# A change to a kernel

A Trainium2 kernel in raw Bass. Each change is traced through the code before it is run; then its result is given, and at the end why.

## The inputs

From the reference program:

~~~python
D_MODEL = 1024
BATCH = 1
SEQ = 256
DEPTH = 2
N_MIXERS = 4
PLE_DIM = 256
ALPHA = (2 * DEPTH) ** 0.25
BETA_INIT = (8 * DEPTH) ** -0.25
LN_EPS = 1e-5
GM_CHUNK = 128
GM_WIDTH = 2 * D_MODEL
GM_GROUPS = 8
FOX_HEADS = 16
FOX_HEAD_DIM = D_MODEL // FOX_HEADS
FOX_BLOCK = 128
GDN_HEADS = 8
GDN_DK = 128
GDN_DV = 128
GDN_CONV = 4
GDN_CHUNK = 64
SSD_INNER = 2 * D_MODEL
SSD_HEAD_DIM = 64
SSD_HEADS = SSD_INNER // SSD_HEAD_DIM
SSD_GROUPS = 4
SSD_STATE = 128
SSD_CONV = 4
SSD_CHUNK = 64
D_FF = 3584
N_EXPERTS = 8
TOP_K = 2
N_LAYERS_PER_MIXER = tuple((DEPTH - m + N_MIXERS - 1) // N_MIXERS for m in range(N_MIXERS))
N_DENSE = (DEPTH + 1) // 2
N_MOE = DEPTH // 2
kernel_name = "hybrid_interleaved_gmlp_fox_gdn_ssd_moe"
~~~

The reference program's inputs, by name, type and shape:

~~~text
x: float32 [1, 256, 1024]
p: float32 [2, 1, 256, 256]
ln_g: float32 [2, 2, 1024]
ln_b: float32 [2, 2, 1024]
gm_w_in: float32 [1, 1024, 4096]
gm_b_in: float32 [1, 4096]
gm_ln_g: float32 [1, 2048]
gm_ln_b: float32 [1, 2048]
gm_w_s: float32 [1, 8, 128, 128]
gm_b_s: float32 [1, 8, 128]
gm_w_out: float32 [1, 2048, 1024]
fox_w_in: float32 [1, 1024, 3088]
fox_b_f: float32 [1, 16]
fox_w_out: float32 [1, 1024, 1024]
gdn_w_in: float32 [0, 1024, 4112]
gdn_conv_w: float32 [0, 4, 3072]
gdn_a_log: float32 [0, 8]
gdn_dt_bias: float32 [0, 8]
gdn_norm_g: float32 [0, 128]
gdn_w_out: float32 [0, 1024, 1024]
ssd_w_in: float32 [0, 1024, 5152]
ssd_conv_w: float32 [0, 4, 3072]
ssd_conv_b: float32 [0, 3072]
ssd_dt_bias: float32 [0, 32]
ssd_a_log: float32 [0, 32]
ssd_d: float32 [0, 32]
ssd_norm_g: float32 [0, 2048]
ssd_w_out: float32 [0, 2048, 1024]
ffn_w_gate: float32 [1, 1024, 3584]
ffn_w_up: float32 [1, 1024, 3584]
ffn_w_down: float32 [1, 3584, 1024]
moe_w_router: float32 [1, 1024, 8]
moe_w_gate: float32 [1, 8, 1024, 3584]
moe_w_up: float32 [1, 8, 1024, 3584]
moe_w_down: float32 [1, 8, 3584, 1024]
ple_w_gate: float32 [2, 1024, 1024]
ple_b_gate: float32 [2, 1024]
ple_w_proj: float32 [2, 256, 1024]
~~~

## The kernel

This version passes the check below. Parts that the changes do not touch are left out, as marked.

~~~python
from contextlib import ExitStack
import concourse.bass as bass
from concourse import mybir
F32 = mybir.dt.float32
F32R = mybir.dt.float32r
BF16 = mybir.dt.bfloat16
I32 = mybir.dt.int32
ALU = mybir.AluOpType
ACT = mybir.ActivationFunctionType
AX = mybir.AxisListType.X
P = 128
W = 512
# ... lines 13 to 16 left out
CAP = 96
# ... lines 18 to 20 left out
LN_EPS = 1e-5
def build_trunk(nc, x, p, ln_g, ln_b, gm_w_in, gm_b_in, gm_ln_g, gm_ln_b, gm_w_s, gm_b_s, gm_w_out,
                fox_w_in, fox_b_f, fox_w_out, ffn_w_gate, ffn_w_up, ffn_w_down,
                moe_w_router, moe_w_gate, moe_w_up, moe_w_down, ple_w_gate, ple_b_gate, ple_w_proj, out):
    _, S, D = x.shape
    DEPTH = p.shape[0]
    PD = p.shape[3]
    T = S // P
# ... lines 29 to 33 left out
    DH = D // H
    FA = DH + 2
    F = ffn_w_down.shape[1]
    NE = moe_w_router.shape[2]
# ... lines 38 to 53 left out
    NPAN = F // PANEL
    QTR = PANEL // 4
# ... lines 56 to 60 left out
    ROUNDS = -(-S // CAP)
    NQ = CAP * 4
    assert N_RING % RING == 0 and F % PANEL == 0 and QTR == CH * G3 and RING * SLOT == (RAW + 2 * SPL + 2) * 4 * W
    assert ROUNDS * CAP >= S and CAP == 3 * G3
    BIG = NE - FEW
    assert CUT == 2 * G3
    def cut_to(e):
        return CUT if e >= BIG else CAP
    def first_row(e):
        return e * CAP if e < BIG else BIG * CAP + (e - BIG) * CUT
# ... lines 71 to 83 left out
    GX_BANK = (4, 6, 7, 3, 5, 1, 0, 4, 3, 5, 2, 3, 5, 2, 3, 5)
    AHEAD = 7
    XT_AT = (0, 2, 3, 4, 5, 6, 1, 7)
    EXPERTS_AT = (((0, 0, 1), (1, BIG, 1), (2, 1, 2)), ((0, 3, 3), (3, NE - 1, 1)))
    HALF_1 = 1
    def gate_banks(b):
        return (1, 4) if narrow(b) else (0, 1, 4)
    def up_banks(b):
        return (6, 7) if narrow(b) else (6, 7, 0)
    SEL_J = 0
    ADD_AT = {len(ORDER) - 1: (0, 1, 2, 3)}
    LAST_BANKS = (4, 6, 0, 1)
    GATE_BANKS = (2, 3, 5, 4)
    FIN_COLS = (0, 2, 4, 1, 3, 5)
    STEP_AFTER = {(3, 1): 0, (3, 2): 1, (3, 3): 2, (4, 0): 3, (4, 1): 4, (4, 2): 5, (4, 3): 6,
                  (5, 0): 7, (5, 1): 8, (5, 2): 9, (5, 3): 10}
    ROWS = BIG * CAP + FEW * CUT
    TABLE = ROUNDS * ROWS
    PIECES = ((0, 0, 2), (1, 0, 2), (2, 0, 2), (3, 0, 1), (3, 1, 1), (0, 2, 1), (1, 2, 1), (2, 2, 1), (3, 2, 1))
    GIN_ORDER = [*range(N_GIN // 2, N_GIN), *range(N_GIN // 2)]
    LINE = 512
    base = (nc.sbuf_base + LINE - 1) // LINE * LINE
    cursor = [base]
    def at(name, shape, dt, offset=None):
# ... lines 108 to 110 left out
        if offset is None:
# ... lines 112 to 128 left out
    par_b = keep("par_b", [P, 4, D])
# ... lines 130 to 140 left out
    every0, e_nxt = at("every0", [P, T, 4, CAP], F32R, nxt)
    sel, nxt = at("sel", [P, T, CAP], F32, nxt)
# ... lines 143 to 150 left out
    every1, e_nxt = at("every1", [P, T, 4, CAP], F32R, ple_b_at)
    assert e_nxt <= ple_b_at + 4 * D
    every = (every0, every1)
    ident = keep("ident", [P, P])
# ... lines 155 to 158 left out
    iota = keep("iota", [P, P])
# ... lines 160 to 174 left out
    stats = keep("stats", [P, T, 4, 6])
    mv = keep("mv", [P, T, 2])
    var = keep("var", [P, T])
# ... lines 178 to 216 left out
    slots = keep("slots", [P, T, ROUNDS * NE])
# ... lines 218 to 220 left out
    wcur = keep("wcur", [P, T])
# ... lines 222 to 231 left out
    acc, nxt = at("acc", [P, T, D], F32, ph)
# ... lines 233 to 269 left out
    ps = [nc.alloc_psum_tensor(f"ps{i}", [P, W], F32) for i in range(8)]
# ... lines 271 to 273 left out
    streams = [dict(hi=sem(f"hi_split{i}"), lo=sem(f"lo_split{i}"), used=sem(f"used{i}"),
                    tp=sem(f"tp_filled{i}"), tp_hi=sem(f"tp_hi{i}"), tp_lo=sem(f"tp_lo{i}"),
                    var=sem(f"ln_var{i}"), std=sem(f"ln_std{i}"), h=sem(f"h_ready{i}"),
# ... lines 277 to 350 left out
    st_copied = sem("st_copied")
# ... lines 352 to 358 left out
    y_copied = sem("y_copied")
# ... lines 360 to 364 left out
    rows_added = sem("rows_added")
# ... lines 366 to 369 left out
    last_full = sem("last_full")
# ... lines 371 to 373 left out
    dve_step2 = sem("dve_step2")
# ... lines 375 to 386 left out
    NB = NE * NPAN
# ... lines 388 to 536 left out
    def _(pool):
        step = [0]
        def seq(ins):
            step[0] += 1
            ins.then_inc(const_step, 1)
            pool.wait_ge(const_step, step[0])
# ... lines 543 to 545 left out
        seq(pool.affine_select(out=ident[:, :], in_=ident[:, :], compare_op=ALU.not_equal, fill=1.0, base=0,
                               pattern=[[-1, P]], channel_multiplier=1))
        seq(pool.memset(ones[:, :], 1.0))
        seq(pool.affine_select(out=upper[:, :], in_=ones[:, :], compare_op=ALU.is_ge, fill=0.0, base=0,
                               pattern=[[1, P]], channel_multiplier=-1))
        seq(pool.memset(mask_f[:, :], 0.0))
        seq(pool.affine_select(out=mask_f[:, :], in_=mask_f[:, :], compare_op=ALU.is_ge, fill=-1e30, base=0,
                               pattern=[[-1, P]], channel_multiplier=1))
# ... lines 554 to 565 left out
        pool.memset(short_by[:, BIG:NE], float(CAP - CUT)).then_inc(const_ready, 1)
# ... lines 567 to 603 left out
        def gather_rows(first, rows):
            for i in range(2 * T):
                if i == 3:
                    pool.wait_ge(rows_added, first + 1)
# ... lines 608 to 615 left out
        with pool.If(pool.value_load(cnt_i[0:1, 0:1], min_val=0, max_val=S + CAP - CUT) > CAP):
            pool.wait_ge(rows_ready, 2)
            for b in range(2):
                pool.wait_ge(y_stored[b], 32 * (4 * ROUNDS - b))
            gather_rows(2 * T, 1 + TABLE - CUT)
    @block.scalar
    def _(act):
# ... lines 623 to 646 left out
        def ln_sqrt(k, which=0, m=slice(None)):
            act.wait_ge(streams[which]["var"], k)
            nc.scalar.activation(std[:, m], var[:, m], ACT.Sqrt).then_inc(streams[which]["std"], 1)
# ... lines 650 to 697 left out
        for m in range(T):
            nc.scalar.mul(acc[:, m, :], h[:, m, :], ALPHA).then_inc(acc_init, 1)
# ... lines 700 to 782 left out
        def small_out(times, bank, n, tok=slice(0, S)):
# ... lines 784 to 789 left out
        def fin_out(i):
            act.wait_ge(s0["used"], G_FIN + 2 * i + 2)
            what, half = FIN_COLS[i] // 2, FIN_COLS[i] % 2
            for m in range(T):
                bank = ps[((i + 1) % 2 * 2 if i < 3 else 0) + m]
                if what < 2:
                    dst = (q_nat, k_nat)[what][:, m, half * (H // 2):(half + 1) * (H // 2), 0:DH]
                    src = bank[:, :].rearrange("p (h d) -> p h d", d=DH)
                    ins = nc.scalar.mul(dst, src, DH ** -0.5) if what == 0 else nc.scalar.copy(dst, src)
                else:
                    ins = nc.scalar.copy(v_nat[:, m, half * W:(half + 1) * W], bank[:, :])
                ins.then_inc(fin_copied, 1)
# ... lines 802 to 872 left out
        def store(e, ready, reuse, copied, row):
# ... lines 874 to 877 left out
            if e >= BIG:
                nc.scalar.copy(y_out[:, b, 0:W], ps[5][:, :]).then_inc(y_copied, 2)
                act.wait_ge(y_copied, copied)
# ... lines 881 to 884 left out
            nc.scalar.copy(y_out[:, b, 0:W], ps[2][:, :]).then_inc(y_copied, 1)
            nc.scalar.copy(y_out[:, b, W:W + 2 * P], ps[3][:, 0:2 * P]).then_inc(y_copied, 1)
            act.wait_ge(y_copied, copied)
            act.dma_start(table[bass.ds(row, CAP), 0:3 * 2 * P], y_out[0:CAP, b, :]).then_inc(y_stored[b], 16)
            act.dma_start(table[bass.ds(row, CAP), 3 * 2 * P:D].rearrange("(g p) n -> p g n", g=3),
                          y_out[CAP:P, b, :].rearrange("p (g n) -> p g n", g=3)).then_inc(y_stored[b], 16)
        def experts(r, blocks=range(NB)):
            used0, full0, store0, copy0, row0, hid0, gx0 = [0 if r is None else act.snap(r * n)
                                                            for n in (N_RING, 1, 32 * NE // 2, 2 * NE, ROWS, NB, 2 * KD)]
            for b in blocks:
# ... lines 895 to 904 left out
                if b == HALF_1 and r is None:
                    act.wait_ge(gx_full, 2 * KD)
                    for m in range(T):
                        nc.scalar.mul(acc[:, m, :], h[:, m, :], ALPHA).then_inc(acc_init, 1)
# ... lines 909 to 914 left out
                if (e, j) == (NE - 1, SEL_J + 1):
                    act.wait_ge(st_full, full0 + 1)
                    nc.scalar.copy(sel_t[0:CUT, :], ps[0][0:CUT, 0:S]).then_inc(st_copied, 1)
# ... lines 918 to 923 left out
        with act.If(most > CAP):
            experts(None, [NB - 1])
            act.wait_ge(rows_added, 2 * T)
# ... lines 927 to 936 left out
            act.wait_ge(rows_added, 2 * T)
            for m in range(T):
                nc.scalar.mul(acc[:, m, :], h[:, m, :], ALPHA).then_inc(acc_init, 1)
# ... lines 940 to 953 left out
    def _(dve):
        s0 = streams[0]
        step = [0, 0]
        def seq(ins, which=0):
            s = (dve_step, dve_step2)[which]
            step[which] += 1
            ins.then_inc(s, 1)
            dve.wait_ge(s, step[which])
# ... lines 962 to 966 left out
        def rest_at(gv, gs):
            dve.wait_ge(s0["hi"], gv + 1)
            nc.vector.tensor_tensor(split[:, gs % SPL, 1], raw[:, gs % RAW], split[:, gs % SPL, 0].bitcast(F32),
                                    ALU.subtract).then_inc(s0["lo"], 1)
        nt = [0, 0]
        def tp_lo(dst, hi, n=W, which=0):
# ... lines 973 to 975 left out
            nc.vector.tensor_tensor(dst, bank[:, 0:n].rearrange("p (c t) -> p c t", t=P), hi.bitcast(F32),
                                    ALU.subtract).then_inc(st["tp_lo"], 1)
# ... lines 978 to 982 left out
        def ln_var(n_stats, which=0):
            for m in range(T):
                seq(nc.vector.bn_aggr(mv[:, m, :], stats[:, m, 0:n_stats, :].rearrange("p a b -> p (a b)")), which)
            nc.vector.tensor_scalar(var[:, :], mv[:, :, 1], LN_EPS, None, ALU.add)\
                .then_inc(streams[which]["var"], 1)
        def ln_rstd(k, which=0, m=slice(None)):
            dve.wait_ge(streams[which]["std"], k)
            seq(nc.vector.reciprocal(rstd[:, m], std[:, m]), which)
            seq(nc.vector.tensor_tensor(nwt[:, m], rstd[:, m], rstd[:, m], ALU.mult), which)
            seq(nc.vector.tensor_tensor(nwt[:, m], nwt[:, m], var[:, m], ALU.mult), which)
            seq(nc.vector.tensor_scalar(nwt[:, m], nwt[:, m], -0.5, 1.5, ALU.mult, ALU.add), which)
            seq(nc.vector.tensor_tensor(rstd[:, m], rstd[:, m], nwt[:, m], ALU.mult), which)
        def centre(t, m, part, gain, which=0):
            return nc.vector.scalar_tensor_tensor(out=t[:, m, part], in0=t[:, m, part], scalar=mv[:, m, 0:1],
                                                  in1=gain, op0=ALU.subtract, op1=ALU.mult)
        def scale_bias(dst, t, m, part, bias):
            return nc.vector.scalar_tensor_tensor(out=dst[:, m, part], in0=t[:, m, part],
                                                  scalar=rstd[:, m:m + 1], in1=bias, op0=ALU.mult, op1=ALU.add)
        def acc_stats(m, half, which=0):
            seq(nc.vector.bn_stats(stats[:, m, half, :], acc[:, m, half * W:(half + 1) * W]), which)
        def norm(k, total, par, n, which=0, meanwhile=None):
            for m in range(T):
                total(m, 0)
                if m > 0 and which == 0:
                    stream_lo(0, m - 1, which)
                acc_stats(m, 0, which)
                if m > 0 and which == 0:
                    stream_lo(1, m - 1, which)
                total(m, 1)
                acc_stats(m, 1, which)
                if m == T - 1 and meanwhile is not None:
                    meanwhile(0)
                seq(nc.vector.bn_aggr(mv[:, m, :], stats[:, m, 0:2, :].rearrange("p a b -> p (a b)")), which)
                nc.vector.tensor_scalar(var[:, m:m + 1], mv[:, m, 1:2], LN_EPS, None, ALU.add)\
                    .then_inc(streams[which]["var"], 1)
                if m == T - 1 and meanwhile is not None:
                    meanwhile(1)
                for half in range(2):
                    part = slice(half * W, (half + 1) * W)
                    seq(centre(acc, m, part, par[:, 2 * n, part]), which)
                    if half == 0:
                        ln_rstd((0 if which else 1 + (k - 1) * T) + m + 1, which, slice(m, m + 1))
                    scale_bias(h, acc, m, part, par[:, 2 * n + 1, part]).then_inc(streams[which]["h"], 1)
            if which == 0:
                for q in range(2):
                    stream_lo(q, T - 1, which)
# ... lines 1029 to 1040 left out
        def chunk_lo_of(half, c):
# ... lines 1042 to 1045 left out
            nc.vector.tensor_tensor(split[:, half, 1, c, :], raw[:, half, c, :], split[:, half, 0, c, :].bitcast(F32),
                                    ALU.subtract).then_inc(s0["lo"] if c == 3 else chunk_lo, 1)
# ... lines 1048 to 1061 left out
        def mix(q):
            dve.wait_ge(gm_gelu, N_GIN // 2 + q + 1)
            for m in range(T):
                dve.wait_ge(sv_full, q * T + m + 1)
                for k in range(2):
                    grp = 2 * q + k
                    part = u[:, m, grp * GC:(grp + 1) * GC]
                    nc.vector.scalar_tensor_tensor(out=part, in0=ps[4 + m][:, k * GC:(k + 1) * GC],
                                                   scalar=bs_t[:, grp:grp + 1], in1=part, op0=ALU.add,
                                                   op1=ALU.mult).then_inc(mixed, 1)
        for i in range(N_GIN):
# ... lines 1073 to 1102 left out
            for m, q in {5: [(0, 0)], 6: [(0, 1), (1, 0), (1, 1)]}.get(i, []):
                part = slice(q * D, (q + 1) * D)
                scale_bias(v, v, m, part, par_b[:, 2 + q, :]).then_inc(v_normed, 1)
# ... lines 1106 to 1129 left out
        def part_in(i, n0, gv, bank):
# ... lines 1131 to 1136 left out
            nc.vector.tensor_tensor(part, part, ps[bank][:, :], ALU.add).then_inc(part_added, 1)
# ... lines 1138 to 1193 left out
        for i in range(2):
            dve.wait_ge(s0["hi"] if i else down_hi, g + G_DENSE if i else 1)
            nc.vector.tensor_tensor(split[:, ss, 1, 2 * i:2 * i + 2, :],
                                    raw[:, (g + G_DENSE - 1) % RAW, 2 * i:2 * i + 2, :],
                                    split[:, ss, 0, 2 * i:2 * i + 2, :].bitcast(F32), ALU.subtract)\
                .then_inc(s0["lo"] if i else down_lo, 1)
        rest_lo(G_PLE)
        def ple(g0, pp, last):
            st = streams[0]
            for nb in range(2):
# ... lines 1204 to 1207 left out
                part = slice(nb * W, (nb + 1) * W)
                dve.wait_ge(st["used"], g0 + 2 + 2 * nb)
                for m in range(T):
                    nc.vector.tensor_tensor(sig[:, m, part], ps[2 * (1 - nb) + m][:, :], ple_b[:, 0, part], ALU.add)\
                        .then_inc(st["gb"], 1)
                for m in range(T):
                    dve.wait_ge(st["gs"], nb * T + m + 1)
                    seq(nc.vector.tensor_tensor(sig[:, m, part], sig[:, m, part], pp[:, m, part], ALU.mult))
                    nc.vector.tensor_tensor(h[:, m, part], h[:, m, part], sig[:, m, part], ALU.add)\
# ... lines 1217 to 1219 left out
        def gate_lo(n):
            dve.wait_ge(streams[1]["hi"], n + 1)
            nc.vector.tensor_tensor(split1[:, n, 1], raw[:, n], split1[:, n, 0].bitcast(F32), ALU.subtract)\
                .then_inc(streams[1]["lo"], 1)
        def last_ple():
            st = streams[1]
            gate_lo(0)
            for q in range(2):
                dve.wait_ge(st["tp_hi"], T + q + 1)
                nc.vector.tensor_tensor(stream_t(htl, q, 1), ps[6 + q][:, :].rearrange("p (c t) -> p c t", t=P),
                                        stream_t(hth, q, 1).bitcast(F32), ALU.subtract).then_inc(st["tp_lo"], 1)
            for m in range(T):
                for nb in range(2):
# ... lines 1233 to 1238 left out
                    for i in range(pieces):
                        part = slice(nb * W + i * n, nb * W + (i + 1) * n)
                        nc.vector.tensor_tensor(sig[:, m, part], ps[GATE_BANKS[2 * m + nb]][:, i * n:(i + 1) * n],
                                                ple_b[:, 1, part], ALU.add).then_inc(st["gb"], 1)
                    for i in range(pieces):
                        part = slice(nb * W + i * n, nb * W + (i + 1) * n)
                        dve.wait_ge(st["gs"], 2 * m + nb + i + 1)
                        seq(nc.vector.tensor_tensor(sig[:, m, part], sig[:, m, part], pp1[:, m, part], ALU.mult), 1)
                        nc.vector.tensor_tensor(h[:, m, part], h[:, m, part], sig[:, m, part], ALU.add)\
# ... lines 1248 to 1250 left out
        norm(2, last_part, ln0, 1, meanwhile=gate_rest)
# ... lines 1252 to 1254 left out
        nc.vector.tensor_tensor(wfl[:, :, :], wf[:, :, :], wfh[:, :, :].bitcast(F32), ALU.subtract)\
            .then_inc(small_split, 1)
        dve.wait_ge(small_split, 3)
        nc.vector.tensor_tensor(wrl[:, :, :], wr[:, :, :], wrh[:, :, :].bitcast(F32), ALU.subtract)\
            .then_inc(small_split, 1)
        def attend(s):
            if 0 <= s - 2 < H:
# ... lines 1262 to 1264 left out
                for m, (a, b) in enumerate(((0, P), (P, 3 * P))):
                    part = prob[:, hd % 3, a:b]
                    ins = nc.vector.tensor_scalar(part, part, rinv[:, hd % 3, m:m + 1], None, ALU.mult)
                ins.then_inc(at_norm, 1)
            if s >= 6 and s % 2 == 0:
                p = (s - 6) // 2
                dve.wait_ge(at_ohi, p + 1)
                nc.vector.tensor_tensor(o_chunk(p, 1), ps[5][:, 0:S], o_chunk(p, 0).bitcast(F32), ALU.subtract)\
# ... lines 1273 to 1285 left out
        for i in range(3):
            rest_lo(G_FIN + 2 * i + 2)
            if i == 2:
                dve.wait_ge(f_log, 1)
                nc.vector.tensor_tensor(z_f[:, :, :], z_f[:, :, :], a_f[:, :, :], ALU.subtract)\
                    .then_inc(f_logf, 1)
            rest_lo(G_FIN + 2 * i + 3)
            if i == 1:
                dve.wait_ge(f_full, 1)
                dve.wait_ge(bf_landed, 16)
                for m in range(T):
                    seq(nc.vector.tensor_tensor(z_f[:, m, :], ps[4][:, m * H:(m + 1) * H], bf_bc[:, :], ALU.add))
                nc.vector.scalar_tensor_tensor(out=a_f[:, :, :], in0=z_f[:, :, :], scalar=-1.0, in1=z_f[:, :, :],
                                               op0=ALU.mult, op1=ALU.max).then_inc(f_abs, 1)
# ... lines 1300 to 1302 left out
                nc.vector.tensor_scalar(a_f[:, :, :], a_f[:, :, :], 1.0, None, ALU.add).then_inc(f_abs, 1)
        dve.wait_ge(c_full, 1)
        for m in range(T):
# ... lines 1306 to 1308 left out
            nc.vector.tensor_scalar(k_nat[:, m, :, DH], c, -1.0, None, ALU.mult).then_inc(qk_ready, 1)
# ... lines 1310 to 1323 left out
        rest_lo(G_FOUT + 2)
        for m in range(T):
            tp_lo(ptl1[:, :, m * P:(m + 1) * P], pth1[:, :, m * P:(m + 1) * P], 2 * P)
        attend(H + 2)
        rest_lo(G_FOUT + 3)
        attend(H + 4)
        rest_lo(G_PROJ)
        dve.wait_ge(ln1_landed, 64)
# ... lines 1332 to 1338 stand in the diff
                for m in range(T):
                    ramp = iota[:, 0:CAP].rearrange("p (a s) -> p a s", a=1).broadcast_to([P, n, CAP])
                    slot = slots[:, m, at_e(e, n)].rearrange("p (e a) -> p e a", a=1).broadcast_to([P, n, CAP])
                    ins = nc.vector.tensor_tensor(every[half][:, m, a:a + n, :], ramp, slot, ALU.is_equal)
            ins.then_inc(every_ready, 1)
        def rest_x(first, m):
            dve.wait_ge(xh_ready, first + (m + 1))
            nc.vector.tensor_tensor(xl[:, m, :], h[:, m, :], xh[:, m, :].bitcast(F32), ALU.subtract)\
                .then_inc(xl_ready, 1)
        dve.wait_ge(const_ready, 1)
        for m in range(T):
# ... lines 1350 to 1352 left out
            seq(nc.vector.tensor_scalar(eqk[:, m, :], lg[:, m, :], top8[:, m, 0:1], 16.0, ALU.is_equal, ALU.mult))
            seq(nc.vector.scalar_tensor_tensor(out=eqk[:, m, :], in0=lg[:, m, :], scalar=top8[:, m, 1:2],
                                               in1=eqk[:, m, :], op0=ALU.is_equal, op1=ALU.add))
            seq(nc.vector.tensor_tensor(eqk[:, m, :], eqk[:, m, :], prio[:, :], ALU.mult))
# ... lines 1357 to 1362 left out
        nc.vector.tensor_tensor(gap[:, :], top8[:, :, 1], top8[:, :, 0], ALU.subtract).then_inc(gap_ready, 1)
        dve.wait_ge(rank_full, 1)
        ranks = ps[2][:, 0:T * NE].rearrange("p (m e) -> p m e", e=NE)
        seq(nc.vector.tensor_tensor(slots_e[:, :, :], member[:, :, :], ranks, ALU.mult))
        loads = ps[2][:, T * NE:(T + 1) * NE]
        seq(nc.vector.scalar_tensor_tensor(out=load_key[:, :], in0=loads, scalar=16.0, in1=tie[:, :],
                                           op0=ALU.mult, op1=ALU.add))
# ... lines 1370 to 1374 left out
        seq(nc.vector.tensor_reduce(stands[:, :], above[:, :, :], AX, ALU.add))
        seq(nc.vector.tensor_tensor(perm[:, :, :], square(stands[:, :], False), square(iota[:, 0:NE], True),
                                    ALU.is_equal))
        def by_place(dst, src):
            for m in range(T):
                seq(nc.vector.tensor_tensor(picked[:, m, :, :], perm[:, :, :], square(src[:, m, :], False), ALU.mult))
            seq(nc.vector.tensor_reduce(dst, picked[:, :, :, :], AX, ALU.add))
        by_place(slots[:, :, 0:NE], slots_e)
        select_half(0, lambda e, n: slice(e, e + n))
        for m in range(T):
            rest_x(0, m)
        select_half(1, lambda e, n: slice(e, e + n))
        def route_weights():
            seq(nc.vector.tensor_tensor(above[:, :, :], perm[:, :, :], square(number[:, :], False), ALU.mult))
            seq(nc.vector.tensor_reduce(expert_f[:, :], above[:, :, :], AX, ALU.add))
            nc.vector.tensor_copy(expert_i[:, :], expert_f[:, :]).then_inc(placed, 1)
            seq(nc.vector.tensor_tensor(picked[:, 0, :, :], perm[:, :, :], square(loads, False), ALU.mult))
            seq(nc.vector.tensor_reduce(load_at[:, :], picked[:, 0, :, :], AX, ALU.add))
            seq(nc.vector.tensor_tensor(load_at[:, :], load_at[:, :], short_by[:, :], ALU.add))
# ... lines 1394 to 1396 left out
            seq(nc.vector.tensor_tensor(sel1[:, :, :], keyed[:, :, :], wide(two8[:, :, 0]), ALU.is_equal))
            seq(nc.vector.tensor_tensor(sel2[:, :, :], member_at[:, :, :], sel1[:, :, :], ALU.subtract))
            dve.wait_ge(gap_exp, 1)
            seq(nc.vector.tensor_scalar(den[:, :], gap[:, :], 1.0, None, ALU.add))
            seq(nc.vector.reciprocal(w_top[:, 0, :], den[:, :]))
            seq(nc.vector.tensor_tensor(w_top[:, 1, :], w_top[:, 0, :], gap[:, :], ALU.mult))
            for m in range(T):
                seq(nc.vector.tensor_scalar(comb[:, m, 0:NE], sel1[:, m, :], w_top[:, 0, m:m + 1], None, ALU.mult))
                seq(nc.vector.scalar_tensor_tensor(out=comb[:, m, 0:NE], in0=sel2[:, m, :],
                                                   scalar=w_top[:, 1, m:m + 1], in1=comb[:, m, 0:NE],
                                                   op0=ALU.mult, op1=ALU.add))
            for r in range(1, ROUNDS):
                for a, z in ((0, BIG), (BIG, NE)):
                    seq(nc.vector.tensor_scalar(slots[:, :, r * NE + a:r * NE + z], slots[:, :, a:z],
                                                float(-r * cut_to(a)), None, ALU.add))
            nc.vector.tensor_copy(cnt_i[:, :], cnt[:, :]).then_inc(route_ready, 1)
        def rows_of_tokens(rows):
            for k, one in enumerate((sel1, sel2)):
                seq(nc.vector.tensor_tensor(row_pick[:, :, :], row_of[:, :, :], one[:, :, :], ALU.mult))
                seq(nc.vector.tensor_reduce(row_f[:, k, :], row_pick[:, :, :], AX, ALU.add))
            seq(nc.vector.tensor_scalar(row_f[:, :, :], row_f[:, :, :], float(rows - 1), None, ALU.min))
            nc.vector.tensor_copy(row_i[:, :, :], row_f[:, :, :]).then_inc(rows_ready, 1)
        def rows_to_gather():
            for e in range(NE):
                seq(nc.vector.tensor_scalar(row_of[:, :, e], slots[:, :, e], float(first_row(e)), None, ALU.add))
            seq(nc.vector.memset(row_of[:, :, NE - 1], 0.0))
            rows_of_tokens(1 + ROWS - CUT)
        def gathered(half, full):
            for k in range(1, KD, 2):
# ... lines 1426 to 1435 stand in the diff
                        16 * (4 if again else 2))
            dve.wait_ge(acc_init, (again + 2) * T)
            dve.wait_ge(rows_added, again * 2 * T + i)
            nc.vector.scalar_tensor_tensor(out=acc[:, m, :], in0=rows_in[:, i % 3, :], scalar=w_top[:, k, m:m + 1],
                                           in1=acc[:, m, :], op0=ALU.mult, op1=ALU.add).then_inc(rows_added, 1)
        def weights(e):
            nc.vector.tensor_copy(wcur[:, :], comb[:, :, e])
        def experts(r, blocks=range(NB)):
            used0, silu0, hid0, full0, gx0 = [0 if r is None else dve.snap(r * n) for n in (N_RING, 3 * NB, NB, 1, 2 * KD)]
            def hidden(b):
                dve.wait_ge(s0["used"], used0 + (G_MOE + gu_at(b) + 2 * KD))
                banks = up_banks(b)
                for q, bank in enumerate(banks):
                    last = q == len(banks) - 1
                    dve.wait_ge(e_silu, silu0 + (3 * b + (3 if last else q + 1)))
                    ins = nc.vector.tensor_tensor(m_sg[:, q, :], ps[bank][:, 0:QTR], m_sg[:, q, :], ALU.mult)
                    if last:
                        ins.then_inc(e_hid, 1)
            def turn(b, s, groups, t, q):
                tokens, feats = slice(t * G3, (t + 1) * G3), slice(s * G3, (s + 1) * G3)
                part = m_sg[tokens, q:q + 1, :].rearrange("p q (n c) -> p (q c) n", c=CH)
                return nc.vector.transpose((m_bt_last if b == NB - 1 else m_bt)[feats, groups, :, :], part)
            def turn_hidden(b):
                dve.wait_ge(e_hid, hid0 + (b + 1))
                if 0 < b < NB - 1:
# ... lines 1461 to 1468 left out
            for b in blocks:
# ... lines 1470 to 1474 left out
                if (e, j) == (NE - 1, SEL_J):
                    if r is not None:
                        dve.wait_ge(st_full, full0)
                    select(slice(e, e + 1) if r is None else bass.ds(dve.snap(r * NE + e), 1))
                if r is None:
# ... lines 1480 to 1486 left out
        most = dve.value_load(cnt_i[0:1, 0:1], min_val=0, max_val=S + CAP - CUT)
        experts(None, range(NB - 1))
        with dve.If(most > CAP):
            experts(None, [NB - 1])
            with dve.Fori(1, ROUNDS) as r:
# ... lines 1492 to 1497 left out
            for e in range(NE):
                seq(nc.vector.tensor_scalar(row_of[:, :, e], slots[:, :, e], float(first_row(e)), None, ALU.add))
            for r in range(1, ROUNDS):
                for a, z in ((0, BIG), (BIG, NE)):
                    seq(nc.vector.tensor_scalar(row_pick[:, :, a:z], slots[:, :, a:z], float(r * cut_to(a) + 1),
                                                float(ROWS - cut_to(a)), ALU.is_ge, ALU.mult))
                seq(nc.vector.tensor_tensor(row_of[:, :, :], row_of[:, :, :], row_pick[:, :, :], ALU.add))
            last_one = row_of[:, :, NE - 1]
            seq(nc.vector.tensor_scalar(row_f[:, 0, :], slots[:, :, NE - 1], float((ROUNDS - 1) * CUT + 1), None, ALU.is_ge))
            seq(nc.vector.tensor_tensor(row_f[:, 1, :], last_one, row_f[:, 0, :], ALU.mult))
            seq(nc.vector.tensor_tensor(last_one, last_one, row_f[:, 1, :], ALU.subtract))
            rows_of_tokens(1 + TABLE - CUT)
            dve.wait_ge(acc_init, 3 * T)
            for i in range(2 * T):
                add_rows(i, 1)
        with dve.If(most <= CAP):
            experts(None, [NB - 1])
# ... lines 1515 to 1524 stand in the diff
        s0 = streams[0]
        def mm(o, a, b, start, stop):
            return nc.tensor.matmul(o, a, b, start=start, stop=stop)
        def mm3(o, ah, al, slot, c, start, stop):
            w = spare if slot is None else split[:, slot]
            mm(o, ah, w[:, 0, c], start, False)
            mm(o, ah, w[:, 1, c], False, False)
            return mm(o, al, w[:, 0, c], False, stop)
        nt = [0, 0]
        def turn(srcs, which=0):
# ... lines 1535 to 1538 left out
            for c, src in enumerate(srcs):
                last = nc.tensor.transpose(ps[6 + n % 2][:, c * P:(c + 1) * P], src, ident[:, :])
# ... lines 1541 to 1546 left out
        def cols_granules(g, banks, st=s0, g_of=None, fresh=None, between=None):
            for half in range(2):
                if fresh is not None:
                    pe.wait_ge(st["tp_lo"], fresh + T * (half + 1))
                pe.wait_ge(st["lo"], g + half + 1)
                for c in range(4):
                    k = 4 * half + c
                    for m in range(T):
                        tok = slice(m * P, (m + 1) * P)
                        last = mm3(ps[banks[m]][:, :], hth[:, k, tok], htl[:, k, tok],
                                   ((g if g_of is None else g_of) + half) % SPL, c, k == 0, k == KD - 1)
                last.then_inc(st["used"], 1)
                if half == 0 and between is not None:
                    between()
        def cols_by_tile(g, banks, fresh, between=None):
            for m in range(T):
                tok = slice(m * P, (m + 1) * P)
                for half in range(2):
# ... lines 1565 to 1574 left out
                    if m == 0 and half == 1 and between is not None:
                        between()
        def rows_granule(g, ah, al, k0, first, final, banks=(0, 1, 2, 3)):
            pe.wait_ge(s0["lo"], g + 1)
            for kk in range(2):
                for m in range(T):
                    tok = slice(m * P, (m + 1) * P)
# ... lines 1582 to 1585 left out
        def rows_last(g, ah, al, k0):
            pe.wait_ge(s0["lo"], g + 2)
            for m in range(T):
                tok = slice(m * P, (m + 1) * P)
# ... lines 1590 to 1615 left out
        def keep_busy(bank, n, wide=False):
            a, b = (ident, ident) if wide else (ident_b, ones_b)
            for _ in range(n):
                mm(ps[bank][:, 0:P], a[:, :], b[:, :], True, True)
        pe.wait_ge(const_step, 2)
        keep_busy(5, 9, True)
        turn_x(0)
        keep_busy(5, 10, True)
        def spatial(q):
            for m in range(T):
                if q >= 1:
                    pe.wait_ge(mixed, ((q - 1) * T + m + 1) * 2)
                for k in range(2):
                    grp = 2 * q + k
                    last = mm(ps[4 + m][:, k * GC:(k + 1) * GC], ws_t[:, grp, :], v[:, m, grp * GC:(grp + 1) * GC],
# ... lines 1631 to 1636 left out
        for i in range(N_GIN):
# ... lines 1638 to 1644 left out
            if i == 0:
                pe.wait_ge(ws_landed, 16)
                for k in range(2):
                    for c in range(4):
                        last = nc.tensor.transpose(ps[4 + k][:, c * P:(c + 1) * P], ws_raw[:, 4 * k + c, :],
                                                   ident[:, :])
# ... lines 1651 to 1747 left out
        def last_turn(m, between=None):
            for q in range(2):
                if q and between is not None:
                    between()
                pe.wait_ge(streams[1]["h"], 2 * m + q + 1)
                if m:
                    pe.wait_ge(streams[1]["tp_hi"], q + 1)
                for c in range(4):
                    last = nc.tensor.transpose(ps[6 + q][:, c * P:(c + 1) * P],
                                               h[:, m, (4 * q + c) * P:(4 * q + c + 1) * P], ident[:, :])
                last.then_inc(streams[1]["tp"], 1)
# ... lines 1759 to 1791 left out
        def small(bank, n, wsh, wsl, fresh, tiles=range(T)):
# ... lines 1793 to 1802 left out
        def small_turn(bank, n, times, tiles=range(T)):
# ... lines 1804 to 1812 left out
        def attend(s):
# ... lines 1814 to 1826 left out
            if 0 <= s - 1 < H:
# ... lines 1828 to 1838 left out
                mm(bank[:, 2 * P:3 * P], ident_b[:, :], mask[:, :], False, True).then_inc(at_log, 1)
            if s >= 5 and s % 2:
# ... lines 1841 to 1846 left out
                for m in range(T):
                    for b in range(2):
                        hd = 2 * p + b
                        last = mm(ps[5][b * DH:(b + 1) * DH, m * P:S], v_nat[:, m, hd * DH:(hd + 1) * DH],
                                  prob_t[:, b, m * S:m * S + (T - m) * P], m == 0, m == T - 1)
                last.then_inc(at_o, 1)
            if 0 <= s - 3 < H:
# ... lines 1854 to 1857 left out
                for c in range(3):
                    last = nc.tensor.transpose(ps[4][:, c * P:(c + 1) * P], prob[:, hd % 3, c * P:(c + 1) * P],
                                               ident[:, :])
# ... lines 1861 to 1864 left out
        def fin_first():
            def product(k, m):
                tok = slice(m * P, (m + 1) * P)
# ... lines 1868 to 1887 left out
        def fin_block(i):
            for half in range(2):
                pe.wait_ge(s0["lo"], G_FIN + 2 * i + half + 1)
                for c in range(4):
                    k = 4 * half + c
                    for m in range(T):
                        tok = slice(m * P, (m + 1) * P)
# ... lines 1895 to 1900 left out
        def out_granule(g, m):
            tok = slice(m * P, (m + 1) * P)
# ... lines 1903 to 1956 left out
        keep_busy(7, 26)
        pe.wait_ge(mem_ready, T)
        prefix(2, NE, member_b, upper_b, ones_b)
        mm(ps[2][:, T * NE:(T + 1) * NE], ones_b[:, :], member_b[:, 0, :], True, False)
        mm(ps[2][:, T * NE:(T + 1) * NE], ones_b[:, :], member_b[:, 1, :], False, True).then_inc(rank_full, 1)
        def gather(half, at_e, gx0, x_at):
            def products(k, x):
                n = half * KD + k
                for m in range(T):
                    one = every[half][:, m, :, :].rearrange("p e s -> p (e s)")
                    last = mm(ps[GX_BANK[n]][:, 0:NQ], x[:, m, k * P:(k + 1) * P], one, x is xh and m == 0,
                              x is xl and m == T - 1)
                if x is xl:
# ... lines 1970 to 1976 left out
            for k in range(KD):
                n = half * KD + k
                if k >= ahead:
                    same = [a for a in range(n) if GX_BANK[a] == GX_BANK[n]]
                    if same:
                        pe.wait_ge((gx_act, gx_dve)[same[-1] % 2], gx0 + (same[-1] // 2 + 1))
                    products(k, xh)
# ... lines 1984 to 1990 stand in the diff
            silu0, at_e = [n if r is None else pe.snap(r * step + n) for step, n in ((3 * NB, 0), (2, 1))]
            x_at = T if r is None else pe.snap(r * T + T)
            def landed(b, n):
                last_panel = n % RING >= down_at(NB - 1) % RING
                pe.wait_ge(ring_landed[n % RING], (land0_last if last_panel else land0) + 16 * (b + 1))
                return n % RING
            def down_has(b, i):
                if b == NB - 1:
                    pe.wait_ge(ring_landed[down_at(b) % RING + i], land0_last + 16 * (NB + 1))
                else:
                    pe.wait_ge(down_landed[i], down0 + 16 * (b + 1))
            def gate_up(b):
                e = ORDER[b][0]
                for which, banks in enumerate((gate_banks(b), up_banks(b))):
                    if b == 1 and which == 1:
                        pe.wait_ge(e_hid, hid0 + 1)
                    for k in range(KD):
                        slot = landed(b, gu_at(b) + which * KD + k)
                        for q, bank in enumerate(banks):
                            if which == 1 and k == 0 and bank in gate_banks(b):
                                pe.wait_ge(e_silu, silu0 + (3 * b + gate_banks(b).index(bank) + 1))
                            for t in range(4):
# ... lines 2013 to 2016 left out
                                tok = XT_AT[e] % 4 * CAP + grp * G3
                                last = mm(ps[bank][t * G3:(t + 1) * G3, 0:QTR], xt[:, XT_AT[e] // 4, k, tok:tok + G3],
                                          ring[:, slot, quarter * QTR:(quarter + 1) * QTR], k == 0, k == KD - 1)
                        last.then_inc(s0["used"], 1)
            def down(b):
                pe.wait_ge(bt_ready, hid0 + (b + 1))
                j = ORDER[b][1]
                bt = m_bt_last if b == NB - 1 else m_bt
                got = 0
                first = down_at(b) % RING
                for c in range(CH):
                    while got * (1 if b == NB - 1 else 2) < rows_used(c):
# ... lines 2029 to 2031 left out
                    if narrow(b):
                        for t in range(4):
                            last = mm(ps[5][t * G3:(t + 1) * G3, :], bt[:, t % 2, c, :],
                                      row[:, t // 2 * W:(t // 2 + 1) * W], j == 0 and c == 0,
                                      j == NPAN - 1 and c == CH - 1)
                    else:
                        for t, q, n in PIECES:
                            grp, n0 = (t, q) if t < 3 else (q, 3)
# ... lines 2040 to 2045 stand in the diff
            def select_turn():
                pe.wait_ge(sel_ready, sel0 + 1)
                for m in range(T):
                    last = nc.tensor.transpose(ps[0][0:CAP, m * P:(m + 1) * P], sel[:, m, :], ident[:, :])
                last.then_inc(st_full, 1)
            for b in range(NB + 1):
                if b < NB:
# ... lines 2053 to 2064 left out
                        pe.wait_ge(gx_act, gx0 + KD)
                        pe.wait_ge(gx_dve, gx0 + KD)
                    if ORDER[b] == (NE - 1, SEL_J + 1):
                        select_turn()
                if b:
                    e, j = ORDER[b - 1]
                    if j == 0 and e not in (0, BIG):
                        pe.wait_ge(y_copied, copy0 + 2 * (FINISHED.index(e - 1) + 1))
# ... lines 2073 to 2084 stand in the diff
            last_turn(0, lambda: keep_busy(3, 10))
            keep_busy(3, 4)
            last_ple()
        keep_busy(7, 20)
        pe.wait_ge(proj_copied, 4 * T)
        pe.wait_ge(xh_ready, T)
        experts(None)
# ... lines 2092 to 2104 stand in the diff
        "moe_w_router", "moe_w_gate", "moe_w_up", "moe_w_down", "ple_w_gate", "ple_b_gate", "ple_w_proj"]
def kernel(**inputs):
    import numpy as _np
    import concourse.bacc as _bacc
    from concourse import mybir as _mybir
    from concourse.bass_utils import run_bass_kernel_spmd as _run
    nc = _bacc.Bacc("TRN2", target_bir_lowering=False, num_devices=1)
    arrays, args = {}, []
# ... lines 2113 to 2121 left out
~~~

## The check

Each version is built for the chip and then run in the instruction-level simulator with its race detector on. The run must end, and the outputs must be finite and agree with the reference within bounds. A version can fail by a data race, a semaphore race, a deadlock, NaN or inf, wrong values, a read of memory that it has not written, or a refusal by the build. The simulator fills memory that was never written with NaN and refuses most reads of bytes that still belong to an earlier tile.

## Change 1, to the kernel above

~~~diff
--- before.py
+++ after.py
@@ -1332,7 +1332,8 @@
         norm(3, residual(2, G_PROJ), par_b, 0)
         def select(e):
             for m in range(T):
-                ins = nc.vector.tensor_scalar(sel[:, m, :], iota[:, 0:CAP], slots[:, m, e], None, ALU.is_equal)
+                ins = nc.vector.tensor_scalar(sel[:, m, :], iota[:, 0:CAP], slots[:, m, e], wcur[:, m:m + 1],
+                                              ALU.is_equal, ALU.mult)
             ins.then_inc(sel_ready, 1)
         def select_half(half, at_e):
             for a, e, n in EXPERTS_AT[half]:
@@ -1426,10 +1427,6 @@
                 n = half * KD + k
                 dve.wait_ge(gx_full, full + n + 1)
                 nc.vector.tensor_copy(xt[:, half, k, :], ps[GX_BANK[n]][:, 0:NQ]).then_inc(gx_dve, 1)
-        def add_weighted(m, half, bank):
-            part = acc[:, m, half * W:(half + 1) * W]
-            return nc.vector.scalar_tensor_tensor(out=part, in0=ps[bank][:, :], scalar=wcur[:, m:m + 1], in1=part,
-                                                  op0=ALU.mult, op1=ALU.add)
         def add_rows(i, again):
             k, m = i // T, i % T
             dve.wait_ge(rows_landed[i % 3], 16 * ((3 if i % 3 == 0 else 2) if again else 1) if i < 3 else
@@ -1515,10 +1512,21 @@
         dve.wait_ge(rows_added, 2 * T)
         dve.wait_ge(s0["used"], USED_MOE)
         nc.vector.tensor_copy(y_last[0:CUT, W:D], ps[5][CUT:P, :]).then_inc(last_high, 1)
-        def last_total(m, half):
-            dve.wait_ge(last_full, 2 * m + half + 1)
-            seq(add_weighted(m, half, LAST_BANKS[2 * m + half]), 1)
-        norm(1, last_total, par_b, 1, 1)
+        for m in range(T):
+            for half in range(2):
+                dve.wait_ge(last_full, 2 * m + half + 1)
+                seq(nc.vector.bn_stats(stats[:, m, half, :], ps[LAST_BANKS[2 * m + half]][:, :]), 1)
+            seq(nc.vector.bn_aggr(mv[:, m, :], stats[:, m, 0:2, :].rearrange("p a b -> p (a b)")), 1)
+            nc.vector.tensor_scalar(var[:, m:m + 1], mv[:, m, 1:2], LN_EPS, None, ALU.add)\
+                .then_inc(streams[1]["var"], 1)
+            for half in range(2):
+                part = slice(half * W, (half + 1) * W)
+                seq(nc.vector.scalar_tensor_tensor(out=acc[:, m, part], in0=ps[LAST_BANKS[2 * m + half]][:, :],
+                                                   scalar=mv[:, m, 0:1], in1=par_b[:, 2, part],
+                                                   op0=ALU.subtract, op1=ALU.mult), 1)
+                if half == 0:
+                    ln_rstd(m + 1, 1, slice(m, m + 1))
+                scale_bias(h, acc, m, part, par_b[:, 3, part]).then_inc(streams[1]["h"], 1)
         last_ple()
     @block.tensor
     def _(pe):
@@ -1984,7 +1992,13 @@
                 products(k, xl)
         def scatter_last(bank, m, half):
             return mm(ps[bank][:, :], sel_t[0:CUT, m * P:(m + 1) * P], y_last[0:CUT, half * W:(half + 1) * W],
-                      True, True)
+                      False, True)
+        def open_totals(added, copied):
+            pe.wait_ge(rows_added, added)
+            pe.wait_ge(st_copied, copied)
+            for m in range(T):
+                for half in range(2):
+                    mm(ps[LAST_BANKS[2 * m + half]][:, :], ident[:, :], acc[:, m, half * W:(half + 1) * W], True, False)
         def experts(r):
             land0, land0_last, down0, hid0, copy0, sel0, gx0 = [0 if r is None else pe.snap(r * n)
                                              for n in (16 * NB, 16 * (NB + 1), 16 * (NB - 1), NB, 2 * NE, 1, KD)]
@@ -2040,6 +2054,8 @@
                             last = mm(ps[2 + q // 2][t * G3:(t + 1) * G3, q % 2 * 2 * P:(q % 2 + n) * 2 * P],
                                       bt[:, grp, c, :], row[:, n0 * 2 * P:(n0 + n) * 2 * P],
                                       j == 0 and c == 0 and q != 1, j == NPAN - 1 and c == CH - 1 and (n == 2 or q != 0))
+                    if r is None and b == NB - 1 and c == 8:
+                        open_totals(2 * T, 1)
                     freed = rows_freed(c) - (rows_freed(c - 1) if c else 0)
                     if freed:
                         last.then_inc(s0["used"], freed)
@@ -2073,12 +2089,11 @@
                     elif j == 0 and r is not None:
                         pe.wait_ge(y_copied, copy0)
                     down(b - 1)
-        def last_stage(sel_done):
+        def last_stage():
             for m in range(T):
                 for half in range(2):
                     if m == 0:
                         pe.wait_ge((last_low, last_high)[half], 1)
-                        pe.wait_ge(st_copied, sel_done)
                     scatter_last(LAST_BANKS[2 * m + half], m, half).then_inc(last_full, 1)
             n_h[0] = nt[1] = 0
             keep_busy(7, 60)
@@ -2092,13 +2107,14 @@
         pe.wait_ge(route_ready, 1)
         most = pe.value_load(cnt_i[0:1, 0:1], min_val=0, max_val=S + CAP - CUT)
         with pe.If(most <= CAP):
-            last_stage(1)
+            last_stage()
         with pe.If(most > CAP):
             with pe.Fori(1, ROUNDS) as r:
                 pe.wait_ge(y_copied, pe.snap(r * (2 * NE)))
                 pe.wait_ge(xh_ready, pe.snap((r + 1) * T))
                 experts(r)
-            last_stage(ROUNDS)
+            open_totals(4 * T, ROUNDS)
+            last_stage()
     whole.close()
 _INS = ["x", "p", "ln_g", "ln_b", "gm_w_in", "gm_b_in", "gm_ln_g", "gm_ln_b", "gm_w_s", "gm_b_s", "gm_w_out",
         "fox_w_in", "fox_b_f", "fox_w_out", "ffn_w_gate", "ffn_w_up", "ffn_w_down",
~~~

### Trace

1. The diff, in order.
- `select`: adds the pointer scalar `wcur[:, m:m+1]` and a multiply, writing `sel`.
- `add_weighted` is removed. It read a bank and updated `acc` with `wcur`.
- The `last_total`/`norm(1, ...)` tail is replaced by an inline loop. It runs `bn_stats` on PSUM, aggregates, centres from PSUM into `acc`, then applies `ln_rstd` and `scale_bias` with the "h" increments.
- `scatter_last` now has start False.
- `open_totals(added, copied)` is new: four identity matmuls of `acc` into `LAST_BANKS` (4, 6, 0, 1), start True, stop False.
- In `down`, `open_totals(2*T, 1)` is called at `b == NB-1, c == 8`, first pass only.
- `last_stage` loses its `st_copied` wait. The overflow branch calls `open_totals(4*T, ROUNDS)` first.

2. Select operands. T = 2, and the two scalars are `slots[:, m, e]` and `wcur[:, m:m+1]`. The Trainium skill's VectorE page requires two [P,1] scalars in one instruction to share a dtype. `wcur` is F32. The allocation line of `slots` prints no dtype, but its values are used as floats beside F32 tiles. Does `wcur` hold expert NE-1's weights before the select of block (NE-1, 0)? The calls to `weights(e)` are in left-out lines, so this cannot be settled and is not counted as a fault.

3. Arithmetic of the fold. The old total was `acc + wcur * (sel_t.T @ y_last)`. The new one is `I.T @ acc + (wcur*sel)_t.T @ y_last`. Each token has at most one matching slot, so the two agree algebraically. The dtype of `sel_t` is left out. `ident` and `acc` are both F32, and `ident` already serves in matmuls through `keep_busy(..., True)`.

4. Accumulation bits. For each bank, `mm(..., ident, acc, True, False)` covers 128 partitions and 512 columns and clears then sets the bits. `scatter_last` with start False then adds over the same elements. Does another start=True matmul hit banks 4, 6, 0 or 1 in between? On the ordinary path the narrow `down(NB-1)` writes only `ps[5]`, and `last_stage` starts with the scatters. `keep_busy(7, 60)` comes after them and uses bank 7. The sums survive.

5. Earlier readers of the four banks at `open_totals`. In narrow block NB-1, gate banks 1 and 4 are read by ScalarE before `e_silu`, and up banks 6 and 7 by VectorE before `e_hid`. `down` begins with `pe.wait_ge(bt_ready, hid0 + (b+1))`, which follows the hidden product and its transposes. Bank 0 holds the turned `sel`, and its ScalarE read is closed by `st_copied >= 1`. All four banks are free.

6. Can the wait for `rows_added >= 4` inside `down(NB-1)` block for ever? `ADD_AT` puts adds 0 to 3 in the last block. They need gathered rows, and `rows_to_gather` zeroes the NE-1 entry and limits the row numbers to the first `1 + ROWS - CUT` rows of the table. The last expert's output, still being produced, is therefore not needed. The printed dependencies contain no cycle. Some scheduling lines of VectorE are left out. Whether `c == 8` occurs depends on CH, which is also left out: PANEL = 1792 would give QTR 448 and CH 14, with `c == 8` inside.

7. Overflow path. The first opening reads `acc` after `rows_added >= 4`, and ScalarE later rewrites `acc` with ALPHA*h. The body between its two `rows_added` waits is mostly left out. The second opening waits for 4T = 8, which is what `add_rows(i, 1)` for i = 0..3 reaches. `st_copied` gives 1 plus one each for r = 1 and 2, which is 3, and ROUNDS = ceil(256/96) = 3. The counts agree.

8. `acc` in the tail. VectorE now overwrites `acc[:, m, part]` after `last_full >= 2m+2`. Those increments sit on scatter matmuls issued after all four identity matmuls. The Trainium skill's TensorE page states that matmuls start and complete in program order. The reads of `acc` are therefore finished, and this one closes.

9. Lifetime of the four banks in the new tail. The old loop ran `seq(add_weighted(...))` for both halves of a tile before that tile's normalisation, so both banks were drained before any "h" increment. The new loop keeps reading PSUM inside the second half loop. By hand for m = 0:
- waits for `last_full` 1 and 2, with `bn_stats` on `ps[4]` and `ps[6]`;
- half 0: centre reads `ps[LAST_BANKS[0]]` = `ps[4]`; `ln_rstd(1, 1, ...)`; `scale_bias(...).then_inc(streams[1]["h"], 1)`, so h = 1;
- half 1: centre reads `ps[LAST_BANKS[1]]` = `ps[6]`, all 512 columns, then the second increment gives h = 2.

10. Who writes `ps[6]` next? TensorE, after the scatters and `keep_busy(7, 60)`, calls `last_turn(0, ...)`. For q = 0 it does `pe.wait_ge(streams[1]["h"], 2*m + q + 1)`, which is h >= 1. The guard `if m: pe.wait_ge(streams[1]["tp_hi"], q + 1)` is skipped for m = 0. Then come four `nc.tensor.transpose(ps[6 + q][:, c*P:(c+1)*P], h[...], ident)`, which fill all of bank 6.

11. Is there anything that orders those transposes after the half-1 centre? The only handshake from VectorE is h = 1, raised before that centre is issued. The `seq` on the centre increments `dve_step2`, on which the printed TensorE code never waits here. `keep_busy(7, 60)` precedes the h wait and only spends time. The `between` callback with `keep_busy(3, 10)` fires at q = 1, after the bank-6 writes. Nothing closes the question: VectorE reads bank 6 while TensorE may overwrite it, on the same bytes. The PSUM page of the Trainium skill also makes a TensorE write and a VectorE read of one bank and quadrant at the same time a collision error.

12. The m = 1 trip. Its banks are 0 and 1, while `last_turn` uses 6 and 7 and the final gates use 2, 3, 5 and 4. Bank 4 was drained before h = 1. Only the half-1 bank of tile 0 is exposed.

13. Weighing. The missing order on `ps[6]` follows from printed lines on either branch that reaches `last_stage`. If the transposes land first, half 1 of tile 0 normalises transposed h values and gives wrong numbers, but that is downstream of the unordered access, which the race detector should report first. The placement of `weights(e)` stays an unseen secondary risk. The forecast is a data race on PSUM bank 6.

Verdict before the run: it fails with a data race (chance of passing: 4 in 100).

### Result

The version failed with a data race.

~~~text
PsumBankConflict: PSUM bank conflict (core 0): PE WRITE(ps6) and the earlier DVE READ(ps6) both use PSUM bank 6, partitions 0-31, and nothing orders them: the earlier instruction is DVE instruction #873 and engine PE is only synchronized with DVE instructions through #872.
Prior Instruction I-7655 : DVE TensorScalarPtr out=[dt.float32@acc_142_set+512:[[2048, 128], [1, 512]]] in=[dt.float32@ps6_set:[[512, 128], [1, 512]], dt.float32@mv_93_set:[[4, 128], [1, 1]], dt.float32@par_b_57_set+2560:[[4096, 128], [1, 512]]] op0=AluOpType.subtract reverse0=False op1=AluOpType.mult reverse1=False apply_transpose=False is_tensor_scalar_addr=False is_scalar_tensor_tensor=True is_tensor_tensor_scan=False negate_second_output=False  update:S[dve_step2]++1
Current Instruction I-15241 :  PE Matmult wait:S[h_ready1]>=1 out=[dt.float32@ps6_set:[[512, 128], [1, 128]]] in=[dt.float32@ident_74_set:[[128, 128], [1, 128]], dt.float32@h_49_set:[[2048, 128], [1, 128]]] start_tensor_calc=True stop_tensor_calc=True is_transpose=True tile_size=(128, 128) tile_position=(0, 0) 
~~~

## Trying a fix

Steps 9 to 11 found this fault. PE I-15241 is the first bank-6 transpose, released by h_ready1>=1; DVE #873 (I-7655) is tile 0's half-1 centre reading ps6, one past #872, the last instruction covered. Both centres must precede the tile's first h increment.

~~~diff
--- before.py
+++ after.py
@@ -1525,6 +1525,7 @@
                                                    scalar=mv[:, m, 0:1], in1=par_b[:, 2, part],
                                                    op0=ALU.subtract, op1=ALU.mult), 1)
-                if half == 0:
-                    ln_rstd(m + 1, 1, slice(m, m + 1))
+            ln_rstd(m + 1, 1, slice(m, m + 1))
+            for half in range(2):
+                part = slice(half * W, (half + 1) * W)
                 scale_bias(h, acc, m, part, par_b[:, 3, part]).then_inc(streams[1]["h"], 1)
         last_ple()
~~~

Both centres now complete under seq before ln_rstd and the first h increment, so h >= 1 covers the reads of ps[4] and ps[6]. Tile 1 gains the same order. Increment counts and operands stay unchanged, and no wait is added. The remaining risk is a fault hidden later: the left-out placement of weights(e), the dtype of sel_t, or the overflow path's reuse of acc. The run got past select, which lowers the first. Chance of passing: 83 in 100.

The patched version passed the check.

The pass confirms that ordering both centres before the tile's first h increment closes the conflict; the patched version was not run on a chip. The patch cures the fault and gives up the overlap of half 1's centre with the first transposes. "Both centres must precede" is too strong: this conflict needs only that the read of `ps[6]` be ordered before the bank-6 transposes. `LAST_BANKS = (6, 4, 0, 1)` would likely also serve, but it was not run. The forecast's remarks on `weights(e)` and `sel_t` concern left-out lines.

## Why change 1 failed

The deciding rule is the one in the printed report: a TensorE write and an earlier VectorE read of one bank and quadrant must be ordered, not merely kept apart in time, which is all that the rule step 11 takes from the PSUM page speaks of. Before the change, `seq(add_weighted(...))` drained both banks of a tile before its first h increment. That page gives `PSUM_COLLISION` and wrong data for an overlap, so a chip is exposed to harm as well; this was not run on one.

The trace in hindsight. The forecast was right, and steps 9 to 11 decided it. The failing run also reached the tail, so the wait in step 6 did not block it. Step 2 left the placement of `weights(e)` open. Its lines remain unseen, but the patched version kept the new `select` and passed, so no fault from it showed in the check. Step 6's CH = 14 rested on an assumed PANEL, and step 7 on a mostly left-out overflow body. Step 4 followed only the ordinary path, and whether the overflow branch was taken is not shown.

To carry over. When a fused tail keeps reading PSUM after its first "ready" increment, list each bank read after that increment and compare it with the banks that the woken TensorE code writes before a wait that covers the read. Check the first trip apart, since guards such as `if m:` are skipped there.
